# A change to a kernel

A Trainium2 kernel in raw Bass for eight cores. Each change is traced through the code before it is run; then its result is given, and at the end why.

## The reference

~~~python
import jax, jax.numpy as jnp
from jax import lax
import numpy as np
D_MODEL = 1024
BATCH = 2
SEQ = 8192
DEPTH = 2
N_META = 16
CONV_WIDTH = 3
N_HEADS = 16
HEAD_DIM = 64
N_KV_HEADS = 4
Q_PER_KV = N_HEADS // N_KV_HEADS
WINDOW = 128
BLOCK = 128
ROPE_THETA = 10000.0
N_GROUPS = 4
EXPERTS_PER_GROUP = 8
N_EXPERTS = N_GROUPS * EXPERTS_PER_GROUP
TOP_K = 2
D_EXPERT = 256
N_A_LAYERS = DEPTH // 2
N_B_LAYERS = DEPTH - N_A_LAYERS
NORM_EPS = 1e-5
NEG_INF = -1e30
kernel_name = "yoco_shortconv_swa_sink_hier_moe"
def rms_norm(x, g):
    xf = x.astype(jnp.float32)
    y = xf * lax.rsqrt(jnp.mean(xf * xf, axis=-1, keepdims=True) + NORM_EPS)
    return (y * g.astype(jnp.float32)).astype(x.dtype)
def rope(x, pos):
    half = HEAD_DIM // 2
    inv_freq = ROPE_THETA ** (-jnp.arange(half, dtype=jnp.float32) / half)
    ang = pos.astype(jnp.float32)[:, None] * inv_freq[None, :]
    cos = jnp.cos(ang)[None, :, None, :]
    sin = jnp.sin(ang)[None, :, None, :]
    xf = x.astype(jnp.float32)
    x1, x2 = xf[..., :half], xf[..., half:]
    out = jnp.concatenate([x1 * cos - x2 * sin, x2 * cos + x1 * sin], axis=-1)
    return out.astype(x.dtype)
def short_conv_mixer(xn, w_in, conv_w, w_out):
    gate_b, gate_c, v = jnp.split(xn @ w_in, 3, axis=-1)
    u = gate_c * v
    L = u.shape[1]
    up = jnp.pad(u, ((0, 0), (CONV_WIDTH - 1, 0), (0, 0)))
    conv = up[:, 0:L] * conv_w[0]
    for i in range(1, CONV_WIDTH):
        conv = conv + up[:, i:i + L] * conv_w[i]
    return (gate_b * conv) @ w_out
def _to_blocks(t, pad):
    widths = [(0, 0), (pad, 0)] + [(0, 0)] * (t.ndim - 2)
    t = jnp.pad(t, widths)
    return t.reshape((t.shape[0], t.shape[1] // BLOCK, BLOCK) + t.shape[2:])
def _band(tb):
    widths = [(0, 0), (1, 0)] + [(0, 0)] * (tb.ndim - 2)
    prev = jnp.pad(tb[:, :-1], widths)
    return jnp.concatenate([prev, tb], axis=2)
def shared_kv(h, kv_norm_g, w_kv, pos):
    B, L, _ = h.shape
    pad = (-L) % BLOCK
    k, v = jnp.split(rms_norm(h, kv_norm_g) @ w_kv, 2, axis=-1)
    k = rope(k.reshape(B, L, N_KV_HEADS, HEAD_DIM), pos)
    v = v.reshape(B, L, N_KV_HEADS, HEAD_DIM)
    return _band(_to_blocks(k, pad)), _band(_to_blocks(v, pad))
def sliding_window_attention(xn, w_q, w_o, sinks, k_band, v_band, pos):
    B, L, _ = xn.shape
    pad = (-L) % BLOCK
    n_blk = (L + pad) // BLOCK
    q = rope((xn @ w_q).reshape(B, L, N_HEADS, HEAD_DIM), pos)
    q = _to_blocks(q, pad).reshape(B, n_blk, BLOCK, N_KV_HEADS, Q_PER_KV, HEAD_DIM)
    s = jnp.einsum('bnqkgd,bnjkd->bnkgqj', q, k_band,
                   preferred_element_type=jnp.float32) * (HEAD_DIM ** -0.5)
    qi = jnp.arange(BLOCK)[:, None]
    kj = jnp.arange(2 * BLOCK)[None, :]
    diff = qi - kj + BLOCK
    band = (diff >= 0) & (diff < WINDOW)
    kpos = (jnp.arange(n_blk)[:, None] - 1) * BLOCK + kj - pad
    valid = band[None] & (kpos >= 0)[:, None, :]
    s = jnp.where(valid[None, :, None, None], s, NEG_INF)
    sink = jnp.broadcast_to(
        sinks.astype(jnp.float32).reshape(1, 1, N_KV_HEADS, Q_PER_KV, 1, 1),
        s.shape[:-1] + (1,))
    p = jax.nn.softmax(jnp.concatenate([s, sink], axis=-1), axis=-1)[..., :-1]
    o = jnp.einsum('bnkgqj,bnjkd->bnqkgd', p.astype(v_band.dtype), v_band)
    o = o.reshape(B, n_blk * BLOCK, N_HEADS * HEAD_DIM)[:, pad:]
    return o @ w_o
def hierarchical_moe(xn, rg_w, rg_b, re_w, re_b, w_gate, w_up, w_down):
    shape = xn.shape
    t = xn.reshape(-1, shape[-1])
    T = t.shape[0]
    g_logits = (t @ rg_w + rg_b).astype(jnp.float32)
    g_idx = jnp.argmax(g_logits, axis=-1)
    g_w = jnp.take_along_axis(jax.nn.softmax(g_logits, axis=-1), g_idx[:, None], axis=-1)
    e_logits = (t @ re_w + re_b).astype(jnp.float32).reshape(T, N_GROUPS, EXPERTS_PER_GROUP)
    e_sel = jnp.take_along_axis(e_logits, g_idx[:, None, None], axis=1)[:, 0]
    top_v, top_i = lax.top_k(e_sel, TOP_K)
    top_w = jax.nn.softmax(top_v, axis=-1) * g_w
    expert_id = g_idx[:, None] * EXPERTS_PER_GROUP + top_i
    combine = jnp.sum(jax.nn.one_hot(expert_id, N_EXPERTS, dtype=jnp.float32)
                      * top_w[..., None], axis=1).astype(t.dtype)
    out = jnp.zeros_like(t)
    for e in range(N_EXPERTS):
        hdn = jax.nn.silu(t @ w_gate[e]) * (t @ w_up[e])
        out = out + (hdn * combine[:, e:e + 1]) @ w_down[e]
    return out.reshape(shape)
def setup_inputs(seed: int = 0) -> dict:
    key = jax.random.key(seed)
    ks = jax.random.split(key, 21)
    D, F, E, G = D_MODEL, D_EXPERT, N_EXPERTS, N_GROUPS
    nrm = lambda k, s, sc: jax.random.normal(k, s, jnp.float32) * sc
    gain = lambda k, s: 1.0 + 0.02 * jax.random.normal(k, s, jnp.float32)
    return {
        "x": nrm(ks[0], (BATCH, SEQ, D), 1.0),
        "meta_tokens": nrm(ks[1], (N_META, D), 1.0),
        "conv_norm_g": gain(ks[2], (N_A_LAYERS, D)),
        "conv_w_in": nrm(ks[3], (N_A_LAYERS, D, 3 * D), D ** -0.5),
        "conv_w": nrm(ks[4], (N_A_LAYERS, CONV_WIDTH, D), CONV_WIDTH ** -0.5),
        "conv_w_out": nrm(ks[5], (N_A_LAYERS, D, D), D ** -0.5),
        "kv_norm_g": gain(ks[6], (D,)),
        "w_kv": nrm(ks[7], (D, 2 * N_KV_HEADS * HEAD_DIM), D ** -0.5),
        "attn_norm_g": gain(ks[8], (N_B_LAYERS, D)),
        "w_q": nrm(ks[9], (N_B_LAYERS, D, N_HEADS * HEAD_DIM), D ** -0.5),
        "w_o": nrm(ks[10], (N_B_LAYERS, N_HEADS * HEAD_DIM, D), (N_HEADS * HEAD_DIM) ** -0.5),
        "sinks": nrm(ks[11], (N_B_LAYERS, N_HEADS), 0.5),
        "ffn_norm_g": gain(ks[12], (DEPTH, D)),
        "router_group_w": nrm(ks[13], (DEPTH, D, G), D ** -0.5),
        "router_group_b": nrm(ks[14], (DEPTH, G), 0.01),
        "router_expert_w": nrm(ks[15], (DEPTH, D, E), D ** -0.5),
        "router_expert_b": nrm(ks[16], (DEPTH, E), 0.01),
        "w_gate": nrm(ks[17], (DEPTH, E, D, F), D ** -0.5),
        "w_up": nrm(ks[18], (DEPTH, E, D, F), D ** -0.5),
        "w_down": nrm(ks[19], (DEPTH, E, F, D), F ** -0.5),
        "final_norm_g": gain(ks[20], (D,)),
    }
def reference(x, meta_tokens, conv_norm_g, conv_w_in, conv_w, conv_w_out, kv_norm_g, w_kv,
              attn_norm_g, w_q, w_o, sinks, ffn_norm_g, router_group_w, router_group_b,
              router_expert_w, router_expert_b, w_gate, w_up, w_down, final_norm_g):
    B = x.shape[0]
    meta = jnp.broadcast_to(meta_tokens.astype(x.dtype)[None], (B, N_META, x.shape[-1]))
    h = jnp.concatenate([meta, x], axis=1)
    pos = jnp.arange(h.shape[1], dtype=jnp.int32)
    k_band, v_band = None, None
    for layer in range(DEPTH):
        if layer < N_A_LAYERS:
            i = layer
            h = h + short_conv_mixer(rms_norm(h, conv_norm_g[i]), conv_w_in[i], conv_w[i], conv_w_out[i])
        else:
            j = layer - N_A_LAYERS
            if j == 0:
                k_band, v_band = shared_kv(h, kv_norm_g, w_kv, pos)
            h = h + sliding_window_attention(rms_norm(h, attn_norm_g[j]), w_q[j], w_o[j], sinks[j],
                                             k_band, v_band, pos)
        h = h + hierarchical_moe(rms_norm(h, ffn_norm_g[layer]), router_group_w[layer],
                                 router_group_b[layer], router_expert_w[layer], router_expert_b[layer],
                                 w_gate[layer], w_up[layer], w_down[layer])
    h = rms_norm(h, final_norm_g)
    return h[:, N_META:]
~~~

## The kernel

This version passes the check below. Parts that the changes do not touch are left out, as marked.

~~~python
import numpy as np
from contextlib import ExitStack
import concourse.bass as bass
import concourse.mybir as mybir
from concourse.bass_utils import run_bass_kernel_spmd
F32 = mybir.dt.float32
BF16 = mybir.dt.bfloat16
ALU = mybir.AluOpType
AF = mybir.ActivationFunctionType
AX = mybir.AxisListType
I32 = mybir.dt.int32
U16 = mybir.dt.uint16
D = 1024
NCH = 8
# ... lines 15 to 19 left out
NKV = TT - 2
NKB = NKV // 128
NE = 32
EPS = 1e-5
TW = 256
CAP = 160
OVROWS = 2048
NSLOT = 32 * CAP + 16 * OVROWS
# ... lines 28 to 41 left out
NOV = [n_overflow(TT - 2), n_overflow(OWN)]
ALONE = 2
CONV_TILES = [(0, 130)] + [(HALO + TW * k, TW) for k in range(OWN // TW)]
TILES = [[(2, 128)] + [(HALO + TW * k, TW) for k in range(OWN // TW)], [(HALO + TW * k, TW) for k in range(OWN // TW)]]
NT0 = len(CONV_TILES)
class Eng:
# ... lines 48 to 51 left out
    def wait_ge(self, sem, n):
        n += self.start.get(sem.name, 0) if n > 0 else 0
        if n > self.seen.get(sem.name, 0):
# ... lines 55 to 60 stand in the diff
    def din(name, shape, dt=F32):
        return nc.dram_tensor(name, list(shape), dt, kind="ExternalInput").ap()
    xT_d = din("xT", [D, TT])
    gains_d = din("gains", [128, 6, 8])
    ident_d = din("ident", [128, 128])
    w_in_d = din("w_in", [8, 128, 3 * D])
    cw_d = din("cw", [128, 8, 3])
    w_out_d = din("w_out", [D, D])
# ... lines 69 to 84 left out
    xs = nc.dram_tensor("xs", [NSLOT, D], U16).ap()
    ys = nc.dram_tensor("ys", [NSLOT, D], I32).ap()
    wb_d = [nc.dram_tensor("wb%d" % l, [NE * 128, 6144], BF16).ap() for l in range(2)]
    with ExitStack() as es:
        made, spare, start = {}, [], {}
        def S(name):
            if name not in made:
                fresh = name.rstrip("0123456789") in SOFT or not spare
                made[name] = es.enter_context(nc.semaphore(name)) if fresh else spare.pop()
            return made[name]
# ... lines 95 to 108 left out
        def scatter(dst, idx, src, n):
            return nc.gpsimd.indirect_dma_start(out=dst, out_offset=bass.IndirectOffsetOnAxis(ap=idx, axis=0), in_=src, in_offset=None,
                                                bounds_check=bound(n), oob_is_err=False)
        nsb = [0]
        def sb(stack, name, shape, dt):
            nsb[0] += 1
            return stack.enter_context(nc.sbuf_tensor("sb%d_%s" % (nsb[0], name), list(shape), dt))
# ... lines 116 to 120 left out
        ps = es.enter_context(nc.psum_tensor("psb", [128, 4096], F32))
# ... lines 122 to 128 left out
        slot = [sb(es, "slot%d" % i, [128, NKB, 2], I32) for i in range(2)]
        slotw = [sb(es, "slotw%d" % i, [128, NKB, 2], F32) for i in range(2)]
        cnt = [sb(es, "cnt%d" % i, [128, 32], F32) for i in range(2)]
        arena = sb(es, "arena", [128, 4, 6144], BF16)
        flat = arena[:, :, :].rearrange("p a b -> p (a b)")
# ... lines 134 to 138 left out
        c_base, c_rest, c_delta, c_turn, c_w4, c_w32, c_thr, c_j, c_i32, c_one32, c_p = [
            cc(k) for k in ("base", "rest", "delta", "turn", "w4", "w32", "thr", "j", "i32", "one32", "p")]
        xT3 = xT_d.rearrange("(c p) t -> p c t", p=128)
# ... lines 142 to 147 stand in the diff
            return 2 * d - 1 if l == 0 and d else 2 * d
# ... lines 149 to 155 stand in the diff
            for e in range(NE):
                seq.append(("m", e))
                late, of = e - ALONE + 2, NE - ALONE
                want = (late * NOV[l] + of - 1) // of if late > 0 else 0
                while done < min(want, NOV[l]):
                    seq.append(("o", done))
                    done += 1
            SEQS.append(seq)
# ... lines 164 to 185 left out
        def go(l, j):
            return j + NOV[0] * l
        nbar = [0]
        def barrier(waits, table=None):
            nbar[0] += 1
            for name, n in waits:
                pool.wait_ge(S(name), n)
            nc.tensor.drain().then_inc(S("bar"), 1)
            nc.scalar.drain().then_inc(S("bar"), 1)
            nc.vector.drain().then_inc(S("bar"), 1)
            if table is not None:
                overflow_dve(table)
            nc.gpsimd.drain().then_inc(S("bar"), 1)
            for e in (pe, act, dve, pool, sp):
                e.wait_ge(S("bar"), 4 * nbar[0])
        def SQ_act(p, sq, t0, n, lo, hi):
            nc.scalar.activation(out=sq[:, lo:hi, :n], in_=h[:, lo:hi, t0:t0 + n], func=AF.Square).then_inc(S("sq" + p), 1)
        def SS_pe(sq, bank, n, lo, hi):
            for c in range(lo, hi):
                mm = nc.tensor.matmul(ph(bank, 0, n), lhsT=onesb[:], rhs=sq[:, c, :n], start=(c == 0), stop=(c == NCH - 1))
            return mm
# ... lines 207 to 213 left out
        def dispatch_buffers(stack, l, x32):
            B = {}
            B["rstd"] = sb(stack, "rstdR", [128, TW], F32)
            B["wr"] = sb(stack, "wr", [128, NCH, 36], F32)
            B["rb"] = sb(stack, "rb", [128, 36], F32)
# ... lines 219 to 225 stand in the diff
            B["sel"] = sb(stack, "r_sel", [128, 2, 2, 32], F32)
            B["sel1"], B["sel2"] = [B["sel"][:, :, i, :] for i in range(2)]
            B["pick"] = sb(stack, "r_pick", [128, 2, 2, 32], F32)
            B["tt"] = B["pick"][:, :, 0, :]
            B["selb"] = sb(stack, "r_selb", [128, 2, 32], BF16)
            B["sf"] = sb(stack, "r_sf", [128, 2, 2], F32)
            return B
        nrv = [0]
        def dispatch_act(l, d, i, B):
# ... lines 235 to 246 left out
            elif i in (3, 4):
# ... lines 248 to 250 left out
                nc.scalar.activation(out=B["xnb"][:, c:c + 4, :n], in_=B["x32"][:, c:c + 4, :n], func=AF.Copy).then_inc(S("xnb"), 1)
# ... lines 252 to 256 left out
                rows_act(l, d, 1, B)
            if i == g["dvx"]:
                act.wait_ge(S("dv"), D_ + 1)
# ... lines 260 to 269 stand in the diff
            g = STAGE[l]
            if i == 1:
                if l == 0:
                    pe.wait_ge(S("lnA"), min(d + 3, NT0))
# ... lines 274 to 277 left out
            elif i == g["route"]:
# ... lines 279 to 281 left out
                for b in range(nb):
                    for c in range(NCH):
                        pe.wait_ge(S("x32"), 8 * D_ + c + 1)
                        mm = nc.tensor.matmul(ps[:, 3584 + 64 * b:3584 + 64 * b + 36], lhsT=B["x32"][:, c, 128 * b:128 * b + 128], rhs=B["wr"][:, c, :],
                                              start=(c == 0), stop=(c == NCH - 1))
                mm.then_inc(S("logits"), 1)
# ... lines 288 to 290 left out
            elif i == g["rows"] + 1 and nb == 2:
                pe.wait_ge(S("xr"), b0 + 1)
                rows_pe(l, d, 1, B)
            elif i == g["place"]:
                pe.wait_ge(S("xr"), b0 + nb)
# ... lines 296 to 301 left out
                for b in range(nb):
                    mm = nc.tensor.matmul(ps[:, base + 64:base + 96], lhsT=ones1[:], rhs=B["selb"][:, b, :], start=(b == 0), stop=(b == nb - 1))
                mm.then_inc(S("place"), 1)
        def rows_pe(l, d, b, B):
            pe.wait_ge(S("xnb"), 2 * tile_id(l, d) + 2)
            pv = ps[:, 3584:4096].bitcast(BF16)
            for c in range(NCH):
                mm = nc.tensor.transpose(out=pv[:, c * 128:(c + 1) * 128], in_=B["xnb"][:, c, 128 * b:128 * b + 128], identity=identb[:])
            mm.then_inc(S("rowsT"), 1)
        def dispatch_dve(l, d, i, B, gi, xk_read=0, xq_read=0):
# ... lines 312 to 360 left out
            elif i == g["place"]:
# ... lines 362 to 365 left out
                nc.vector.tensor_tensor(out=cnt[l][:], in0=ps[:, base + 64:base + 96], in1=cnt[l][:], op=ALU.add).then_inc(S("cnt"), 1)
# ... lines 367 to 375 left out
            elif i == g["send"]:
                dve.wait_ge(S("pick"), D_ + 1)
                V(nc.vector.tensor_reduce(out=B["sf"][:, 0:nb, :], in_=B["pick"][:, 0:nb, :, :], axis=AX.X, op=ALU.add))
                nc.vector.tensor_copy(out=slot[l][:, blk0:blk0 + nb, :], in_=B["sf"][:, 0:nb, :]).then_inc(S("slot"), 1)
        nrp = [0]
        def dispatch_pool(l, d, i, B):
# ... lines 382 to 388 left out
            if i == STAGE[l]["slots"]:
                pool.wait_ge(S("cnt"), D_ + 1)
                pool.wait_ge(S("slot"), D_)
# ... lines 392 to 400 left out
                nc.gpsimd.tensor_tensor(out=B["pick"][:, 0:nb, :, :], in0=B["sel"][:, 0:nb, :, :],
                                        in1=T("val").unsqueeze(2).to_broadcast([128, nb, 2, 32]), op=ALU.mult).then_inc(S("pick"), 1)
            if i != STAGE[l]["send"]:
# ... lines 404 to 416 stand in the diff
            le, lc = room[:, 800:800 + 32 * J], room[:, 800 + 32 * J:800 + 64 * J]
            O, at = {}, 512
            for k, n in (("nov", 32), ("cum", 32), ("ej", J), ("cp", J), ("bj", J), ("cn", J), ("ri", J), ("iv", J)):
# ... lines 420 to 422 left out
            le = le.rearrange("p (j x) -> p j x", j=J)
            lc = lc.rearrange("p (j x) -> p j x", j=J)
            jr = c_j[:, 0:J]
# ... lines 426 to 429 left out
            jx = lambda ap: ap.unsqueeze(2).to_broadcast([128, J, 32])
# ... lines 431 to 448 left out
            V(nc.vector.tensor_scalar(out=O["ri"], in0=O["ri"], scalar1=-2.0, scalar2=float(-15 * OVROWS - 1), op0=ALU.mult, op1=ALU.add))
            V(nc.vector.scalar_tensor_tensor(out=O["ri"], in0=O["ej"], scalar=16.0, in1=O["ri"], op0=ALU.is_ge, op1=ALU.mult))
            V(nc.vector.tensor_tensor(out=O["iv"], in0=O["iv"], in1=O["ri"], op=ALU.add))
            V(nc.vector.tensor_copy(out=o_rx[l][:], in_=O["iv"]))
            V(nc.vector.tensor_scalar(out=O["ri"], in0=O["ej"], scalar1=128.0, scalar2=c_p, op0=ALU.mult, op1=ALU.add))
            nc.vector.tensor_copy(out=o_rw[l][:], in_=O["ri"]).then_inc(S("table"), 1)
            dve.wait_ge(S("table"), 2 * l + 1)
            nc.vector.memset(arena[:, 3, :], 0.0).then_inc(S("table"), 1)
        def copy_w(l, i):
            e = COPIED[l][i]
            pool.wait_ge(S("cp%d%d" % (l, i % 4)), 16 * (i // 4))
            nc.gpsimd.dma_start(out=wb_d[l][e * 128:(e + 1) * 128, :], in_=wcat_d[l][e * 128:(e + 1) * 128, :]).then_inc(S("cp%d%d" % (l, i % 4)), 16)
        def load_w(l, e):
            g = gm(l, e)
            nc.gpsimd.dma_start(out=arena[:, g % 3, :], in_=wcat_d[l][e * 128:(e + 1) * 128, :]).then_inc(S("w%d" % (g % 3)), 16)
        def load_copied(l, e):
            g, i = gm(l, e), COPIED[l].index(e)
            sp.wait_ge(S("cp%d%d" % (l, i % 4)), 16 * (i // 4 + 1))
            nc.sync.dma_start(out=arena[:, g % 3, :], in_=wb_d[l][e * 128:(e + 1) * 128, :]).then_inc(S("wc%d" % (g % 3)), 16)
        def weights_at(l, e):
            g = gm(l, e)
            mine = [x for x in range(g + 1) if x % 3 == g % 3 and (x % NE in COPIED[x // NE]) == (e in COPIED[l])]
            return "wc%d" % (g % 3) if e in COPIED[l] else "w%d" % (g % 3), 16 * len(mine)
        nc.gpsimd.dma_start(out=h[:, :, x_cols(0)], in_=xT3[:, :, x_cols(0)]).then_inc(S("x0"), 16)
# ... lines 473 to 487 left out
        def phase_conv():
            with ExitStack() as st:
# ... lines 490 to 501 left out
                STEPS = 8 * NT0 + 7 + 13
                def wcol(j, c, part):
                    a = (j % 2) * 3072 + (c * 3 + part) * 128
                    return arena[:, j // 2, a:a + 128]
# ... lines 506 to 509 left out
                def conv_pool():
                    for j in range(8):
                        if j == 1:
                            nc.gpsimd.dma_start(out=h[:, :, x_cols(1)], in_=xT3[:, :, x_cols(1)]).then_inc(S("x1"), 16)
                        nc.gpsimd.dma_start(out=arena[:, j // 2, (j % 2) * 3072:(j % 2) * 3072 + 3072], in_=w_in_d[j]).then_inc(S("win%d" % j), 16)
                    nc.gpsimd.dma_start(out=h[:, :, x_cols(2)], in_=xT3[:, :, x_cols(2)]).then_inc(S("x2"), 16)
# ... lines 516 to 531 stand in the diff
                                load_w(0, e)
                def J_pe(s):
                    ti, j = s // 8, s % 8
# ... lines 535 to 539 left out
                    for part, (bank, half) in enumerate(((bA, 0), (bA, 1), (bB, 0))):
                        if part == 2:
                            pe.wait_ge(S("u"), s - 1)
                        for c in range(NCH):
                            mm = nc.tensor.matmul(ph(bank, half, n), lhsT=wcol(j, c, part), rhs=xn[ti % 2][:, c, :n],
                                                  start=(c == 0), stop=(c == NCH - 1))
                        if part:
                            mm.then_inc(S(("jgate", "jval")[part - 1]), 1)
                def WOUT_pe(d, o):
# ... lines 549 to 552 left out
                    for jo in (2 * o, 2 * o + 1):
                        for c in range(NCH):
                            mm = nc.tensor.matmul(ph(4 + o % 2, jo % 2, n), lhsT=w_out[:, c, jo * 128:(jo + 1) * 128], rhs=y[d % 2][:, c, :n],
                                                  start=(c == 0), stop=(c == NCH - 1))
                    mm.then_inc(S("wo"), 1)
                def SSA_pe(ti, half):
# ... lines 559 to 561 left out
                    mm = SS_pe(xn[ti % 2], 6, CONV_TILES[ti][1], 4 * half, 4 * half + 4)
                    if half:
                        mm.then_inc(S("ssA"), 1)
# ... lines 565 to 580 left out
                def E1_act(s):
# ... lines 582 to 586 left out
                    nc.scalar.activation(out=gcs[s % 2][:, :n], in_=ph(bA, 1, n), func=AF.Copy).then_inc(S("gcs"), 1)
                    act.wait_ge(S("ymul"), s - 3)
                    nc.scalar.activation(out=gbs[s % 4][:, :n], in_=ph(bA, 0, n), func=AF.Copy).then_inc(S("gbs"), 1)
                    act.wait_ge(S("u"), s + 1)
                    act.wait_ge(S("uhalo"), s - 7)
                    nc.scalar.activation(out=cv[s % 4][:, :n], in_=u[:, j, 0:n], func=AF.Copy, scale=cw[:, j, 0:1]).then_inc(S("tap0"), 1)
                def E4_act(s):
                    ti, j = s // 8, s % 8
                    n = CONV_TILES[ti][1]
                    act.wait_ge(S("tap2"), s + 1)
                    act.wait_ge(S("tap0"), s + 1)
# ... lines 598 to 604 stand in the diff
                    act.wait_ge(S("cw"), 16)
                    act.wait_ge(S("x0"), 16)
                    SQA_act(0, 0)
                    SQA_act(0, 1)
                    RS_act("A", 0, rstd, 6, CONV_TILES[0][1])
                    for k in range(STEPS):
# ... lines 611 to 615 left out
                        if k < NS and ti < NT0:
# ... lines 617 to 644 left out
                def conv_dve():
# ... lines 646 to 650 left out
                    for k in range(STEPS):
# ... lines 652 to 681 left out
                        for d in range(NT0):
# ... lines 683 to 686 left out
                    dve.wait_ge(S("logits"), NT0)
                    dve.wait_ge(S("xnb"), 2 * NT0)
                    dve.wait_ge(S("uhalo"), NS)
                conv_sp()
                conv_pool()
# ... lines 692 to 698 stand in the diff
        def phase_moe(l):
            with ExitStack() as st:
                T2 = CAP - 128
                J = NOV[l]
                seq = SEQS[l]
                K = len(seq)
                G0 = len(SEQS[0]) * l
                wov = sb(st, "wov", [128, 6144], BF16)
                xo = [sb(st, "xo%d" % i, [128, D], BF16) for i in range(5)]
                xg = [sb(st, "xg%d" % i, [128, D], BF16) for i in range(3)]
                xh = [sb(st, "xh%d" % i, [128, D], BF16) for i in range(2)]
# ... lines 710 to 716 left out
                def w_of(kind, i):
                    if kind == "m":
                        return arena[:, gm(l, i) % 3, :]
                    return arena[:, 3, :] if go(l, i) % 2 == 0 else wov[:, :]
                def wait_weights(kind, i):
# ... lines 722 to 724 left out
                    else:
                        pe.wait_ge(S("wo%d" % (go(l, i) % 2)), 16 * (go(l, i) // 2 + 1))
                def load_x(e):
                    g = gm(l, e)
                    if e % 4 == 0:
                        gh = e // 4 + 8 * l
                        sp.wait_ge(S("turn"), turn_id[("h", l, e // 4 - 2)] + 1 if e >= 8 else 0)
                        nc.sync.dma_start(out=xh[gh % 2][:].bitcast(U16), in_=xs[4096 + e * T2:4096 + e * T2 + 128, :]).then_inc(S("xh%d" % (gh % 2)), 16)
# ... lines 733 to 739 stand in the diff
                    for k in range(K):
                        for kk in (0, 1, 2, 3) if k == 0 else (k + 3,):
                            if kk < K and seq[kk][0] == "m" and seq[kk][1] + 3 < NE:
                                load_x(seq[kk][1] + 3)
                        kind, i = seq[k]
                        if kind == "m":
# ... lines 746 to 748 left out
                            if i + 3 < NE and i + 3 in COPIED[l]:
                                sp.wait_ge(S("down"), G0 + k + 1)
                                load_copied(l, i + 3)
                            sp.wait_ge(S("y67"), G0 + k + 1)
                            nc.sync.dma_start(out=ys[4096 + i * T2:4096 + (i + 1) * T2, :], in_=yh[g % 2][:].bitcast(I32)).then_inc(S("yh%d" % (g % 2)), 16)
                def load_xo(j):
                    g = go(l, j)
                    pool.wait_ge(S("turn"), turn_id[("o", l, j - 5)] + 1 if j >= 5 else 0)
                    gather(xo[g % 5][:].bitcast(U16), o_rx[l][:, j:j + 1], xs[:], NSLOT - 1).then_inc(S("xo%d" % (g % 5)), 16)
                def load_wo(j):
                    g = go(l, j)
                    pool.wait_ge(S("down"), unit_o[(l, j - 2)] + 1 if j >= 2 else 0)
                    if j == 0 and len(COPIED[l]) == NE:
                        for q in range(4):
# ... lines 763 to 779 stand in the diff
                                load_xo(seq[kk][1] + 5)
# ... lines 781 to 792 stand in the diff
                        pool.wait_ge(S("down"), max(unit_m[(0, 29)], unit_o[(0, NOV[0] - 1)]) + 1)
                        nc.gpsimd.dma_start(out=flat[:, 16384:18432], in_=wk_d[:]).then_inc(S("wk"), 16)
                        nc.gpsimd.dma_start(out=flat[:, 18432:20480], in_=wv_d[:]).then_inc(S("wv"), 16)
                def turn_pe(t, src):
# ... lines 797 to 800 left out
                    pv = ps[:, (n % 2) * 512:(n % 2) * 512 + 512].bitcast(BF16)
                    for c in range(NCH):
                        mm = nc.tensor.transpose(out=pv[:, c * 128:(c + 1) * 128], in_=src[:, c * 128:(c + 1) * 128], identity=identb[:])
                    mm.then_inc(S("turn"), 1)
                def XT_pe(k):
                    kind, i = seq[k]
                    if kind == "o":
                        g = go(l, i)
                        pe.wait_ge(S("xo%d" % (g % 5)), 16 * (g // 5 + 1))
# ... lines 810 to 820 left out
                def GU_pe(k):
                    kind, i = seq[k]
                    G = G0 + k
# ... lines 824 to 830 left out
                    for q in range(4):
# ... lines 832 to 834 left out
                        for c in range(NCH):
                            col = (q // 2) * 2048 + c * 256 + f * 128
                            mm = nc.tensor.matmul(ps[:, bank * 512 + f * n:bank * 512 + (f + 1) * n], lhsT=w_[:, col:col + 128], rhs=x_[:, c, 0:n],
                                                  start=(c == 0), stop=(c == NCH - 1))
                        if f:
                            mm.then_inc(S(("gate", "up")[q // 2]), 1)
# ... lines 841 to 843 left out
                def DN_pe(k):
                    kind, i = seq[k]
                    G = G0 + k
# ... lines 847 to 849 left out
                    for (a, b, bank) in parts:
# ... lines 851 to 854 left out
                        for f in range(2):
                            for half in range(2):
                                col = 4096 + f * 1024 + half * 512
                                mm = nc.tensor.matmul(ps[0:b - a, (bank + half) * 512:(bank + half + 1) * 512], lhsT=hd[G % 2][:, f, a:b],
                                                      rhs=w_[:, col:col + 512], start=(f == 0), stop=(f == 1))
                        mm.then_inc(S("down128" if bank == 4 else "down"), 1)
# ... lines 861 to 871 left out
                def XT_act(k):
# ... lines 873 to 878 left out
                    nc.scalar.activation(out=xT[gm(l, i) % 5][:, :, 0:128], in_=ps[:, (n % 2) * 512:(n % 2) * 512 + 512].bitcast(BF16).rearrange("p (c x) -> p c x", c=NCH),
                                         func=AF.Copy).then_inc(S("xt_act"), 1)
                def GU_act(k):
                    kind, i = seq[k]
                    G = G0 + k
# ... lines 884 to 888 left out
                def DN_act(k):
                    kind, i = seq[k]
                    G = G0 + k
                    act.wait_ge(S("down"), G + 1)
                    if kind == "m":
                        g = gm(l, i)
                        act.wait_ge(S("yh%d" % (g % 2)), 16 * (g // 2))
                        nc.scalar.activation(out=yh[g % 2][:], in_=ps[0:T2, 3072:4096], func=AF.Copy).then_inc(S("y67"), 1)
                    else:
                        g = go(l, i)
                        act.wait_ge(S("yo%d" % (g % 2)), 16 * (g // 2))
                        nc.scalar.activation(out=yo[g % 2][:], in_=ps[:, 3072:4096], func=AF.Copy).then_inc(S("y67"), 1)
# ... lines 901 to 926 left out
                def GU_dve(k):
                    kind, i = seq[k]
                    G = G0 + k
# ... lines 930 to 932 left out
                    dve.wait_ge(S("down"), G - 1)
                    nc.vector.tensor_tensor(out=hd[G % 2][:, :, 0:n], in0=ps[:, 1536:1536 + 2 * n].rearrange("p (f x) -> p f x", f=2),
                                            in1=sil[G % 2][:, :, 0:n], op=ALU.mult).then_inc(S("hd"), 1)
                def DN_dve(k):
                    kind, i = seq[k]
                    if kind == "m":
                        g = gm(l, i)
                        dve.wait_ge(S("down128"), g + 1)
                        dve.wait_ge(S("ym%d" % (g % 2)), 16 * (g // 2))
                        nc.vector.tensor_copy(out=ym[g % 2][:], in_=ps[:, 2048:3072]).then_inc(S("ymc"), 1)
                def moe_dve():
                    XT_dve(0)
                    XT_dve(1)
                    GU_dve(0)
                    XT_dve(2)
                    for k in range(K):
                        if k + 1 < K:
                            GU_dve(k + 1)
                        if k + 3 < K:
# ... lines 952 to 958 left out
                barrier(ys_landed(l))
# ... lines 960 to 962 left out
        def phase_stream():
            with ExitStack() as st:
# ... lines 965 to 989 left out
                OT = [sb(st, "OT%d" % i, [128, NCH, TW], BF16) for i in range(2)]
                PT = [sb(st, "PT%d" % i, [128, 1024], BF16) for i in range(3)]
# ... lines 992 to 999 left out
                def blocks(ti):
# ... lines 1001 to 1015 left out
                def gather_y(b):
# ... lines 1017 to 1020 left out
                    gather(y1[p][:].bitcast(I32), slot[0][:, b, 0:1], ys[:], NSLOT - 1).then_inc(S("ya%d" % p), 16)
                    pool.wait_ge(S("zmix"), b - 1)
                    gather(y2[p][:].bitcast(I32), slot[0][:, b, 1:2], ys[:], NSLOT - 1).then_inc(S("yb%d" % p), 16)
# ... lines 1024 to 1124 left out
                def PROJ_pe(ti, w3, x_, col):
                    n = tiles[ti][1]
                    for half in range(2):
                        for c in range(NCH):
                            mm = nc.tensor.matmul(ph(4, half, n), lhsT=w3[:, c, col + half * 128:col + half * 128 + 128], rhs=x_[:, c, :n],
                                                  start=(c == 0), stop=(c == NCH - 1))
                    mm.then_inc(S("proj"), 1)
                def VPROJ_pe(ti):
# ... lines 1133 to 1135 left out
                    for b in blocks(ti):
                        bi = b - blk_of(0, ti)
                        for c in range(NCH):
                            mm = nc.tensor.matmul(ph(4, bi), lhsT=xk[:, c, 128 * bi:128 * bi + 128], rhs=wv3[:, c, :],
                                                  start=(c == 0), stop=(c == NCH - 1))
                    mm.then_inc(S("vproj"), 1)
                def SC_pe(ti, s):
# ... lines 1143 to 1149 left out
                    for n_, (K_, Q_) in enumerate(((KA, QA), (KB, QB))):
                        for m in range(2):
                            gs = slice(32 * (g0 + m), 32 * (g0 + m) + 32)
                            mm = nc.tensor.matmul(psum[m][:, :].rearrange("p (i x) -> p i x", i=4), lhsT=K_[gs, r * 128:r * 128 + 128],
                                                  rhs=Q_[q][gs, :, 128 * qb:128 * qb + 128], start=(n_ == 0), stop=(n_ == 1))
                    mm.then_inc(S("score"), 1)
                def PV_pe(ti, v):
                    V_ = unit(ti, v)
# ... lines 1158 to 1164 left out
                    for kbi, lhs in enumerate((Vp[:, (cur - 1) % 6, g, :], Vc[:, cur % 4, g, :])):
                        mm = nc.tensor.matmul(psum[bank][:, :], lhsT=lhs, rhs=PT[(2 * (V_ // 2) + kbi) % 3][:, (v % 2) * 512:(v % 2) * 512 + 512],
                                              start=(kbi == 0), stop=(kbi == 1))
                    mm.then_inc(S("pv"), 1)
                def OPROJ_pe(ti, o):
# ... lines 1170 to 1173 left out
                    for jo in (2 * o, 2 * o + 1):
                        for c in range(NCH):
                            mm = nc.tensor.matmul(ph(5, jo % 2, n), lhsT=wo3[:, c, jo * 128:(jo + 1) * 128], rhs=OT[ti % 2][:, c, :n],
                                                  start=(c == 0), stop=(c == NCH - 1))
                    mm.then_inc(S("oproj"), 1)
                def ZADD_pe(ti, b, hf):
# ... lines 1180 to 1182 left out
                    for c4 in range(4):
                        c = hf * 4 + c4
                        mm = nc.tensor.transpose(out=psum[6][:, c4 * 128:(c4 + 1) * 128], in_=y1[b % 2][:, c * 128:(c + 1) * 128], identity=ident[:])
# ... lines 1186 to 1229 left out
                def PV_act(ti, v):
                    V_ = unit(ti, v)
# ... lines 1232 to 1236 left out
                def VPROJ_act(ti):
                    for b in blocks(ti):
# ... lines 1239 to 1247 left out
                        if kb < 7:
                            nc.scalar.activation(out=Vp[:, kb % 6, :, 64:128], in_=one, func=AF.Copy, scale=kvalid[:, 2, kb:kb + 1]).then_inc(S("vcopy"), 1)
                def ZMIX_act(b):
                    act.wait_ge(S("ya%d" % (b % 2)), 16 * (b // 2 + 1))
                    nc.scalar.activation(out=y1[b % 2][:], in_=y1[b % 2][:], func=AF.Copy, scale=slotw[0][:, b, 0:1]).then_inc(S("zscale"), 1)
                def XH_act(ti, hf):
                    n = tiles[ti][1]
                    act.wait_ge(S("xh"), 2 * ti + hf + 1)
                    for c in range(hf * 4, hf * 4 + 4):
                        nc.scalar.activation(out=xk[:, c, :n], in_=x32[:, c, :n], func=AF.Copy, scale=gains[:, 2, c:c + 1]).then_inc(S("xk"), 1)
                def stream_act():
# ... lines 1259 to 1263 left out
                    for k in range(STEPS):
# ... lines 1265 to 1276 left out
                            RS_act("K", ti, rstd, 6, tiles[ti][1])
# ... lines 1278 to 1284 left out
                        for ti in tiles_at(k, 5):
                            t0, n = tiles[ti]
                            act.wait_ge(S("zadd"), 2 * blocks(ti)[-1] + 2)
# ... lines 1288 to 1365 left out
                    dve.wait_ge(S("xnb"), 34)
                stream_pool()
                stream_sp()
# ... lines 1369 to 1375 stand in the diff
                NV = 5
                y1 = [sb(st, "y1_%d" % i, [128, D], F32) for i in range(AHEAD)]
                y2 = [sb(st, "y2_%d" % i, [128, D], F32) for i in range(AHEAD)]
# ... lines 1379 to 1389 left out
                def final_gather(b):
# ... lines 1391 to 1394 left out
                    gather(y1[p][:].bitcast(I32), slot[1][:, b, 0:1], ys[:], NSLOT - 1).then_inc(S("fy%d" % p), 16)
                    gather(y2[p][:].bitcast(I32), slot[1][:, b, 1:2], ys[:], NSLOT - 1).then_inc(S("fy%d" % p), 16)
# ... lines 1397 to 1417 left out
                def final_act():
                    for k in range(STEPS):
                        if k < NB:
                            act.wait_ge(S("fy%d" % (k % AHEAD)), 32 * (k // AHEAD + 1))
                            nc.scalar.activation(out=y1[k % AHEAD][:], in_=y1[k % AHEAD][:], func=AF.Copy, scale=slotw[1][:, k, 0:1]).then_inc(S("fscale"), 1)
# ... lines 1423 to 1433 left out
                def final_pe():
                    for k in range(STEPS):
                        b = k - 2
                        if 0 <= b < NB:
                            pe.wait_ge(S("fmix"), b + 1)
                            pe.wait_ge(S("fadd"), 2 * (b - 3) + 2)
                            for c in range(NCH):
                                bank = 2 * (b % 3) + c // 4
                                mm = nc.tensor.transpose(out=ps[:, bank * 512 + (c % 4) * 128:bank * 512 + (c % 4) * 128 + 128],
                                                         in_=y1[b % AHEAD][:, c * 128:(c + 1) * 128], identity=ident[:])
                            mm.then_inc(S("fturn"), 1)
# ... lines 1445 to 1496 left out
def prep_shared(inp):
    f = lambda a: np.ascontiguousarray(a, dtype=np.float32)
    S = {}
# ... lines 1500 to 1540 left out
    down = e32 >= 16
# ... lines 1542 to 1577 left out
    S = prep_shared(inp)
# ... lines 1579 to 1592 left out
~~~

## The check

Each version is built for the chip and then run in the instruction-level simulator with its race detector on. The run must end, and the outputs must be finite and agree with the reference within bounds. A version can fail by a data race, a semaphore race, a deadlock, NaN or inf, wrong values, a read of memory that it has not written, or a refusal by the build. The simulator fills memory that was never written with NaN and refuses most reads of bytes that still belong to an earlier tile.

## Change 1, to the kernel above

~~~diff
--- before.py
+++ after.py
@@ -55,6 +55,7 @@
             self.seen[sem.name] = n
             self.eng.wait_ge(sem, n)
 SOFT = {"x", "win", "wout", "zero", "sc", "cp", "w", "xo", "wo", "yo", "wk", "wv", "ya", "yb", "cs", "tab", "wq", "woa", "fy"}
+NXR = [4, 2]
 COPIED = [list(range(3, NE, 2)), list(range(NE))]
 def build_program():
     nc = bass.Bass("TRN2", target_bir_lowering=False)
@@ -142,6 +143,8 @@
         def x_cols(ti):
             t0, n = CONV_TILES[ti]
             return slice(t0, t0 + n)
+        def x_sem(ti):
+            return ("x%d" % ti, 16) if ti < NT0 - 4 else ("x%d" % (ti - (ti - NT0 + 4) % 2), 32)
         def tile_id(l, d):
             return d + 9 * l
         def blk_of(l, d):
@@ -149,7 +152,7 @@
         def blk_id(l, d):
             return blk_of(l, d) + NKB * l
         def sc_count(q, blocks):
-            return 32 * len([b for b in range(blocks) if b % 2 == q])
+            return 32 * len([b for b in range(blocks) if b % 4 == q])
         SEQS = []
         for l in range(2):
             seq, done = [], 0
@@ -219,7 +222,7 @@
             B["x32"] = x32
             B["xnb"] = sb(stack, "xnb", [128, NCH, TW], BF16)
             B["sq"] = sb(stack, "sqR", [128, NCH, TW], BF16) if l == 0 else B["xnb"]
-            B["xr"] = [sb(stack, "xr%d" % i, [128, D], BF16) for i in range(2)]
+            B["xr"] = [sb(stack, "xr%d" % i, [128, D], BF16) for i in range(NXR[l])]
             for k, w in (("lg", 36), ("gmax", 1), ("gm", 4), ("gsh", 4), ("gsum", 1), ("em", 32), ("v1", 1), ("v2", 1), ("tm", 1),
                          ("dv", 1), ("den", 1), ("val", 32), ("pos", 32)):
                 B[k] = sb(stack, "r_" + k, [128, 2, w], F32)
@@ -260,10 +263,10 @@
                 nc.scalar.activation(out=B["dv"][:, 0:nb, :], in_=B["dv"][:, 0:nb, :], func=AF.Exp).then_inc(S("dvx"), 1)
         def rows_act(l, d, b, B):
             bb = blk_id(l, d) + b
-            q = bb % 2
+            old = bb - NXR[l]
             act.wait_ge(S("rowsT"), bb + 1)
-            act.wait_ge(S("sc%d" % q), sc_count(q, bb))
-            nc.scalar.activation(out=B["xr"][q][:], in_=ps[:, 3584:4096].bitcast(BF16), func=AF.Copy).then_inc(S("xr"), 1)
+            act.wait_ge(S("sc%d" % (old % 4)), sc_count(old % 4, old + 1))
+            nc.scalar.activation(out=B["xr"][bb % NXR[l]][:], in_=ps[:, 3584:4096].bitcast(BF16), func=AF.Copy).then_inc(S("xr"), 1)
         def dispatch_pe(l, d, i, B):
             t0, n = TILES[l][d]
             nb, D_, b0 = n // 128, tile_id(l, d), blk_id(l, d)
@@ -404,13 +407,12 @@
                 return
             for b in range(nb):
                 bb = blk_id(l, d) + b
-                q = bb % 2
                 pool.wait_ge(S("slot"), tile_id(l, d) + 1)
                 pool.wait_ge(S("xr"), bb + 1)
                 if l == 0 and bb == 0:
                     pool.wait_ge(S("zero"), 16)
                 for k in range(2):
-                    scatter(xs[:], slot[l][:, blk_of(l, d) + b, k:k + 1], B["xr"][q][:].bitcast(U16), NSLOT - 1).then_inc(S("sc%d" % q), 16)
+                    scatter(xs[:], slot[l][:, blk_of(l, d) + b, k:k + 1], B["xr"][bb % NXR[l]][:].bitcast(U16), NSLOT - 1).then_inc(S("sc%d" % (bb % 4)), 16)
         def overflow_dve(l):
             J = NOV[l]
             room = arena[:, 3, :].bitcast(F32)
@@ -516,16 +518,16 @@
                     for c in range(NCH):
                         nc.gpsimd.dma_start(out=w_out[:, c, :], in_=w_out_d[c * 128:(c + 1) * 128, :]).then_inc(S("wout"), 16)
                     for ti in range(3, NT0):
-                        nc.gpsimd.dma_start(out=h[:, :, x_cols(ti)], in_=xT3[:, :, x_cols(ti)]).then_inc(S("x%d" % ti), 16)
+                        nc.gpsimd.dma_start(out=h[:, :, x_cols(ti)], in_=xT3[:, :, x_cols(ti)]).then_inc(S(x_sem(ti)[0]), 16)
                     pool.wait_ge(S("zrow"), 1)
                     nc.gpsimd.dma_start(out=xs[0:32 * CAP, :].rearrange("(a p) d -> p a d", p=128),
                                         in_=zrow[:].bitcast(U16).unsqueeze(1).to_broadcast([128, 32 * CAP // 128, D])).then_inc(S("zero"), 16)
                     for k in range(STEPS):
                         for d in range(NT0):
                             dispatch_pool(0, d, k - 8 * (d + 1) - 7, B)
-                        if k >= 12 and k % 4 == 0 and (k - 12) // 4 < len(COPIED[0]):
+                        if k >= 28 and (k - 28) % 3 == 0 and (k - 28) // 3 < len(COPIED[0]):
                             pool.wait_ge(S("jval"), min(k, NS))
-                            copy_w(0, (k - 12) // 4)
+                            copy_w(0, (k - 28) // 3)
                         if k == NS - 1:
                             for e in range(3):
                                 pool.wait_ge(S("jval"), NS - 8 + 2 * e + 2)
@@ -598,7 +600,7 @@
                     nc.scalar.activation(out=u[:, j, 0:2], in_=u[:, j, n:n + 2], func=AF.Copy).then_inc(S("uhalo"), 1)
                 def SQA_act(ti, half):
                     t0, n = CONV_TILES[ti]
-                    act.wait_ge(S("x%d" % ti), 16)
+                    act.wait_ge(S(x_sem(ti)[0]), x_sem(ti)[1])
                     act.wait_ge(S("jval"), 8 * (ti - 1))
                     SQ_act("A", xn[ti % 2], t0, n, 4 * half, 4 * half + 4)
                 def conv_act():
@@ -692,7 +694,7 @@
                 conv_pe()
                 conv_act()
                 conv_dve()
-                barrier([("sc%d" % q, sc_count(q, NKB)) for q in range(2)], 0)
+                barrier([("sc%d" % q, sc_count(q, NKB)) for q in range(4)], 0)
                 retire(("jgate", "jval", "gcs", "gbs", "u", "uhalo", "tap0", "tap1", "tap2", "ymul", "xnA"), NS)
                 retire(("wo", "hadd"), 4 * NT0)
                 retire(("ssA", "lnA", "rsA"), NT0)
@@ -733,7 +735,7 @@
                     sp.wait_ge(S("turn"), turn_id[("m", l, e - 3)] + 1 if e >= 3 else 0)
                     nc.sync.dma_start(out=xg[g % 3][:].bitcast(U16), in_=xs[e * 128:(e + 1) * 128, :]).then_inc(S("xg%d" % (g % 3)), 16)
                 def moe_sp():
-                    for q in range(2):
+                    for q in range(4):
                         sp.wait_ge(S("sc%d" % q), sc_count(q, NKB + 16 * l))
                     for e in range(3):
                         load_x(e)
@@ -763,17 +765,18 @@
                             pool.wait_ge(S("cp%d%d" % (l, q)), 16 * (NE // 4))
                     gather(w_of("o", j), o_rw[l][:, j:j + 1], (wb_d if len(COPIED[l]) == NE else wcat_d)[l][:], NE * 128 - 1).then_inc(S("wo%d" % (g % 2)), 16)
                 def moe_pool():
-                    for q in range(2):
+                    for q in range(4):
                         pool.wait_ge(S("sc%d" % q), sc_count(q, NKB + 16 * l))
                     for i in range(5):
-                        nc.gpsimd.memset(xo[i][:], 0.0)
-                    nc.gpsimd.memset(wov[:], 0.0).then_inc(S("cleared"), 1)
+                        mm = nc.gpsimd.memset(xo[i][:], 0.0)
+                    mm.then_inc(S("cleared"), 1)
                     pool.wait_ge(S("cleared"), l + 1)
                     pool.wait_ge(S("table"), 2 * l + 2)
                     for j in range(5):
                         load_xo(j)
                     for j in range(2):
                         load_wo(j)
+                    late = 0
                     for k in range(K):
                         for kk in (0, 1, 2, 3) if k == 0 else (k + 3,):
                             if kk < K and seq[kk][0] == "o" and seq[kk][1] + 5 < J:
@@ -781,12 +784,18 @@
                         kind, i = seq[k]
                         if kind == "m":
                             if i + 3 < NE and i + 3 not in COPIED[l]:
-                                pool.wait_ge(S("down"), G0 + k + 1)
-                                load_w(l, i + 3)
+                                if k + 1 < K and seq[k + 1][0] == "o" and seq[k + 1][1] + 2 < J:
+                                    late = i + 3
+                                else:
+                                    pool.wait_ge(S("down"), G0 + k + 1)
+                                    load_w(l, i + 3)
                         else:
                             g = go(l, i)
                             if i + 2 < J:
                                 load_wo(i + 2)
+                            if late:
+                                load_w(l, late)
+                                late = 0
                             pool.wait_ge(S("y67"), G0 + k + 1)
                             scatter(ys[:], o_rx[l][:, i:i + 1], yo[g % 2][:].bitcast(I32), NSLOT - 1).then_inc(S("yo%d" % (g % 2)), 16)
                     if l == 0:
@@ -1369,7 +1378,7 @@
                 stream_pe()
                 stream_act()
                 stream_dve()
-                barrier([("sc%d" % q, sc_count(q, NKB + 16)) for q in range(2)], 1)
+                barrier([("sc%d" % q, sc_count(q, NKB + 16)) for q in range(4)], 1)
         def phase_final():
             with ExitStack() as st:
                 AHEAD = 6
~~~

### Trace

1. The diff, hunk by hunk.
- `NXR = [4, 2]` is a new constant: row buffers per layer.
- `x_sem` folds the input semaphores of the last four conv tiles into pairs.
- `sc_count` counts modulo 4 instead of 2.
- `B["xr"]` has `NXR[l]` buffers of [128, 1024] bf16.
- `rows_act` waits for the scatter of block `bb - NXR[l]`.
- `dispatch_pool` scatters from `xr[bb % NXR[l]]` on `sc0..sc3`.
- `conv_pool` uses `x_sem` and starts `copy_w` at k = 28 with step 3.
- `SQA_act` waits by `x_sem`.
- The barriers, `moe_sp` and `moe_pool` wait on four `sc`.
- `moe_pool` loses `memset(wov)`, moves the `cleared` increment, and gains `late` for `load_w`.

2. `x_sem`. CONV_TILES starts with (0, 130), and NKB = 17 is consistent with 130 + 8·256 = 2178 columns, so NT0 = 9. Tiles 0 to 4 keep x0..x4 with 16. Tiles 5 and 6 give ("x5", 32), tiles 7 and 8 give ("x7", 32). Can a wait at 32 pass early? Each DMA adds 16 and only two use the name, so 32 means that both are complete. The Trainium skill warns against intermediate values of a shared DMA semaphore, and none is used here. All loads are issued before the k loop of `conv_pool`, so no wait circles back. Closed.

3. `sc`, layer 0. Block bb = 0 has old = -4, `-4 % 4` = 0 and `sc_count(0, -3)` = 0, which is no wait. bb = 4 waits sc0 >= 32, both scatters of block 0. bb = 16 waits sc0 for blocks 0, 4, 8, 12, which is 128. Can block 8's increments fill a wait for block 4? Block 8 is scattered after `pool.wait_ge(S("xr"), 9)`, and ACT writes row 8 only after its wait for block 4. The wait is met by known increments only.

4. `sc`, layer 1. bb = 17 takes buffer 1 and waits old = 15: sc3 >= 128. bb = 18 takes buffer 0 and waits sc0 >= 160 (0, 4, 8, 12, 16). bb = 19 reuses buffer 1 and waits old = 17: sc1 over 1, 5, 9, 13, 17, which is 160. bb = 32 waits old = 30 on sc2. Two blocks on one semaphore are four apart; bb + 4 waits for bb + 2, whose row copy waited for bb, on one in-order ACT stream. Writer and scatter both use `bb % NXR[l]`. Closed.

5. Drains. The conv barrier waits `sc_count(q, 17)`: 160, 128, 128, 128. The stream barrier counts 33 blocks: 288, 256, 256, 256. `moe_sp` and `moe_pool` use the same totals. "sc" is in SOFT, so the new names get their own semaphores, while x6 and x8 are no longer made. The semaphore number does not grow.

6. Space. Layer 0 gains two buffers of 2048 bytes per partition, 4 KiB. The other conv buffers are left out, so no total can be formed.

7. `copy_w`. COPIED[0] has 15 entries (3, 5, ... 31). They go out at k = 28, 31, ... 70, inside STEPS = 72 + 20 = 92. The wait is `jval >= k`, and `dispatch_pool` for the same k stands before it. Does the PE at step k - 1 need Pool work of a later step? The printed J_pe waits name `u` only; Pool's earlier dispatch work has been issued. The per-index count `16 * (i // 4)` is unchanged. No cycle shows in the printed lines.

8. `late`. At an "m" unit i whose next unit is "o" with index j and j + 2 < J, `load_w(i + 3)` moves to the next trip. There `load_wo(j + 2)` waits `down >= unit_o[(l, j)] + 1`, which is G0 + k + 2 and covers the m unit's G0 + k + 1. So the arena slot (i + 3 shares slot with i modulo 3) has been read by PE before it is overwritten. The guard j + 2 < J is the same test that runs `load_wo`. Is a deadlock possible? Down of the o unit needs wo, xo and gate work already issued, and not expert i + 3. Loads per slot keep their order, so the counts of `weights_at` hold. Layer 1 copies every expert and never sets `late`. Closed.

9. `cleared`. The increment sits on the fifth memset, `xo[4]`. The Trainium skill's GPSIMD page says that an instruction completes when all eight cores are done, and each core goes through the instructions in order. The `xo` memsets are therefore finished at `cleared >= l + 1`, and the gathers into `xo` stay ordered.

10. The removed memset of `wov`. Who writes `wov` before PE reads it? Only `gather(w_of("o", j), o_rw[l][:, j:j + 1], ..., NE * 128 - 1)`, for units with odd `go(l, j)`. The helper's scatter twin has `oob_is_err=False`; a row above the bound is skipped. The index is `ej * 128 + c_p`, formed in `scalar1=128.0, scalar2=c_p` with no clamp in the printed lines. Is `ej` 32 for a unit beyond the last overflow? Its computation is left out; a count of cumulated units not above j would give 32, hence index 4096 + p, above 4095, so nothing is written.

11. Is such a unit met? SEQS runs all NOV[l] units, independent of the data. Layer 0 has 2176 tokens times 2 over 32 experts, a mean of 136 against CAP = 160, with a deviation near 11. About half an expert per core overflows. Layer 1 has a mean of 128 and hardly any overflow. So the first unit in `wov` (j = 1, or j = 0 in layer 1 if NOV[0] is odd) is unused on most cores.

12. What does PE read there? `GU_pe` uses `lhsT=w_[:, col:col + 128]` with `w_of` = `wov`, for every unit. The buffer is new in the stack of `phase_moe` and its bytes were another phase's. The other buffer, `arena[:, 3, :]`, still gets `memset(arena[:, 3, :], 0.0)` in `overflow_dve`. Zero rows in `xo` do not help against a NaN weight, and perhaps the read itself is of unwritten bytes. The scatter of the result probably drops such rows, so the outputs could stay clean if the leftovers are finite and the read is allowed. That leaves some room for a pass, as does an unseen clamp of `ej`.

13. Weighing. The semaphore split, the folded x waits, the copy schedule and `late` all close. The one open fault is `wov`, read by matmuls after a gather that may write nothing. The deciding line for `ej` is left out, but the retained zeroing of the sibling buffer and the skip bound both fit an index past the table. Forecast: the run most likely stops at a read of `wov` bytes that this phase never wrote, with NaN on the way as second choice and a pass close behind.

Verdict before the run: it reads memory that it has not written, or goes out of bounds (chance of passing: 42 in 100).

### Result

The version produced NaN or inf.

~~~text
NonfiniteError: sb152_wov has 22 nan elements, 0.13427734375%
~~~

## Trying a fix

Steps 10 to 12 found this: `sb152_wov` is `wov`, and 22 NaN at 0.13427734375% makes 16384 elements, one 128 by 128 `lhsT` slice. The repair tried here defines every row before `load_wo`; the memset alone does that, so its removal is the line to undo.

~~~diff
--- before.py
+++ after.py
@@ -769,6 +769,6 @@
                         pool.wait_ge(S("sc%d" % q), sc_count(q, NKB + 16 * l))
                     for i in range(5):
-                        mm = nc.gpsimd.memset(xo[i][:], 0.0)
-                    mm.then_inc(S("cleared"), 1)
+                        nc.gpsimd.memset(xo[i][:], 0.0)
+                    nc.gpsimd.memset(wov[:], 0.0).then_inc(S("cleared"), 1)
                     pool.wait_ge(S("cleared"), l + 1)
                     pool.wait_ge(S("table"), 2 * l + 2)
~~~

The zeros land before the wait on `cleared`, which stands before every `load_wo`, so rows of `wov` that no gather has filled yet read as zero. The count stays one per layer and no space is added. The remaining risk is a fault that the NaN hid, in the `late` loads or the layer 1 use of the four `sc` semaphores. Both close on the printed lines, so a pass is likely. Chance of passing: 87 in 100.

The patched version passed the check.

The run confirms the cure: zeros in `wov` before its first gather let the version pass with the rest of the change kept. It gives up the removal of that memset and the increment on `xo[4]`. That the 16384 elements are one `lhsT` slice, and that rows are skipped, rests on a fit and on left-out lines. The sibling `arena[:, 3, :]` already has its memset. The patched version was not run on a chip.

## Why change 1 failed

The rule comes from the result: a run fails when a matmul meets NaN in the operand elements that it reads. A gather that may skip rows defines only the rows that it fetches, so the rest keep what stood there. Before the change `nc.gpsimd.memset(wov[:], 0.0)` protected these reads. On a chip the operand would be undefined too. Whether the result is dropped depends on left-out lines for `iv`, so harm to outputs is unclear.

The trace in hindsight. The failure and its cause were forecast rightly, from steps 10 to 12; the kind ranked first was not what the run reported. Step 13, "most likely stops at a read of `wov` bytes that this phase never wrote, with NaN on the way as second choice", is false in its order: `NonfiniteError` named `wov`. Step 12's "the read itself is of unwritten bytes" is not what the run reported; so few NaNs point, likely, to leftovers from earlier use rather than to the fill of memory that was never written.

Step 10 rested on left-out lines for `ej`, step 11 on estimated routing, and step 8 on the unseen `unit_o`. The runs settle that `wov` was used without being fully defined, and that its memset is enough to pass. The patched version keeps the semaphore split, the folded x waits and `late`.

To carry over. When a change removes the clearing of a buffer filled by a bounds-checked gather, check whether the first gather into that buffer can skip any row that a later instruction still reads.
